# A change to a kernel

A Trainium2 kernel in raw Bass. Each change is traced through the code before it is run; then its result is given, and at the end why.

## The inputs

From the reference program:

~~~python
D_MODEL = 1024
BATCH = 1
SEQ = 256
DEPTH = 2
N_MEM = 256
D_FF = 2816
EPS = 1e-6
GLA_HEADS = 4
GLA_DK = D_MODEL // 2 // GLA_HEADS
GLA_DV = D_MODEL // GLA_HEADS
GLA_GATE_RANK = 16
GLA_GATE_TAU = 16.0
GLA_CHUNK = 64
MLA_HEADS = 8
MLA_Q_RANK = 384
MLA_KV_RANK = 256
MLA_NOPE = 128
MLA_ROPE = 64
MLA_DV = 128
ROPE_BASE = 10000.0
Q_BLOCK = 128
MEM_HEADS = 4
MEM_DH = 128
MEM_Q_WIDTH = MEM_HEADS * MEM_DH
MIX_WIDTH = D_MODEL + MEM_Q_WIDTH
GLA_WIDTHS = (GLA_HEADS * GLA_DK, GLA_HEADS * GLA_DK, GLA_HEADS * GLA_DV,
              GLA_GATE_RANK, GLA_HEADS * GLA_DV, MEM_Q_WIDTH)
GLA_IN = sum(GLA_WIDTHS)
GLA_SPLITS = tuple(int(c) for c in np.cumsum(GLA_WIDTHS)[:-1])
MLA_WIDTHS = (MLA_Q_RANK, MLA_KV_RANK, MLA_ROPE, MEM_Q_WIDTH)
MLA_IN = sum(MLA_WIDTHS)
MLA_SPLITS = tuple(int(c) for c in np.cumsum(MLA_WIDTHS)[:-1])
N_GLA = (DEPTH + 1) // 2
N_MLA = DEPTH // 2
HEAD_DIM = 64
N_TOK_HEADS = 12
N_KV_HEADS = 3
GQA_GROUP = N_TOK_HEADS // N_KV_HEADS
def setup_inputs(seed=0):
    out = dict(first_inputs(seed))
    for name, value in second_inputs(seed + 1).items():
        if name != "x":
            out[name + "_2"] = value
    return out
def setup_inputs(seed=0):
    import zlib
    import numpy as np
    out = dict(_drawn_inputs(seed))
    spreads = {}
    factors = {'ffn1_norm': 2.892,
     'ffn2_norm': 3.92,
     'mem_norm': 8.0,
     'memq_norm': 8.0,
     'memk_norm': 8.0,
     'gla_out_norm': 4.428,
     'mla_q_norm': 8.0,
     'mla_kv_norm': 7.179,
     'mla_qn_norm': 8.0,
     'mla_qr_norm': 8.0,
     'mla_kn_norm': 8.0,
     'mla_kr_norm': 8.0,
     'mem_norm_g_2': 6.487,
     'g_mix_post_2': 20.883,
     'attn_sink_2': 64.0,
     'qk_norm_g_2': 38.906,
     'g_ffn_pre_2': 10.334,
     'g_ffn_post_2': 22.27}
    for name, (base, spread) in spreads.items():
        noise = np.random.default_rng([zlib.crc32(name.encode()), seed]).standard_normal(out[name].shape)
        drawn = base * np.exp(spread * noise) if base else spread * noise
        out[name] = __import__('jax').numpy.asarray(drawn.astype(out[name].dtype))
    for name, factor in factors.items():
        out[name] = (out[name] * factor).astype(out[name].dtype)
    return out
~~~

## The kernel

This version passes the check below. Parts that the changes do not touch are left out, as marked.

~~~python
from contextlib import ExitStack
import numpy as np
import concourse.bass as bass
from concourse import mybir
ALU = mybir.AluOpType
ACT = mybir.ActivationFunctionType
F32 = mybir.dt.float32
F32R = mybir.dt.float32r
BF16 = mybir.dt.bfloat16
U32 = mybir.dt.uint32
AX_X = mybir.AxisListType.X
P = 128
S = 256
TT = S // P
# ... lines 15 to 26 left out
GH, GDK, GDV, GC, GTAU, GRANK = 4, 128, 256, 64, 16.0, 16
MH, NOPE, ROPE, MDV, QR, KVR = 8, 128, 64, 128, 384, 256
XH, XD = 4, 128
CW = QR + KVR + ROPE
CQ = 512
QH, KH, HD = 12, 3, 64
QW, KW, MW = QH * HD, KH * HD, 4 * HD
INW = QW + 2 * KW + MW
QKW = QW + KW
# ... lines 36 to 48 left out
HALF = [slice(0, 512), slice(512, D)]
# ... lines 50 to 55 left out
def constants():
    pos = np.arange(S)
    q, k = pos[:, None], pos[None, :]
    cm, sm = rotation(pos, ROPE, 10000.0)
# ... lines 60 to 73 left out
    at, n = {}, 0
    for name, a in parts.items():
        at[name] = (n, n + a.shape[1])
        n += a.shape[1]
    return at, np.concatenate([np.asarray(a, np.float32) for a in parts.values()], 1)
# ... lines 79 to 88 left out
ROW_AT = {"qr": 0, "kr": 64, "qk": 128, "sink": 256}
ROW_W = 256 + QH
def statistics():
    s = []
    for i in range(2):
# ... lines 94 to 96 left out
        else:
            s += [("memq1", "dve", TT * XH, XD), ("cq", "act", 2, QR), ("ckv", "act", 2, KVR),
                  ("kr", "act", 2, ROPE), ("memk1", "dve", TT * XH, XD), ("kn", "dve", TT * MH, NOPE),
                  ("qn", "dve", TT * MH, NOPE), ("qr", "dve", TT * MH, ROPE)]
# ... lines 101 to 109 left out
    at, col, index = {}, 0, {"act": 0, "dve": 0, "fold": 0}
    for n, (name, who, cols, mean) in enumerate(s):
        index[who] += 1
        at[name] = (n + 1, index[who], who, col, cols, mean)
# ... lines 114 to 116 left out
SQUARED = {name: TT * (n + 1) for n, name in enumerate(("memq0", "memq1", "memk1", "kn", "qn", "qr", "bq"))}
QUERY_SCALE = {"memq0": (XH, XD ** -0.5), "memq1": (XH, XD ** -0.5), "qn": (MH, (NOPE + ROPE) ** -0.5),
# ... lines 119 to 139 left out
class Pack:
    def __init__(self, w):
        self.w, self.units, self.turn = w, [], {}
    def rows(self, m, per=1):
        k, c = m.shape
        tiles = m.reshape(k // P, P, c)
        for a in range(0, k // P, per):
            u = np.zeros((P, UNIT), np.float32)
            for n, t in enumerate(tiles[a:a + per]):
# ... lines 149 to 191 left out
    def mla(self):
# ... lines 193 to 197 left out
        q = self.w["mla_w_uq"][0].reshape(QR, MH, NOPE + ROPE)
# ... lines 199 to 222 left out
def build(nc, units, x_in, mem_in, mem2_in, const_in, gain_in, row_in, alpha_in, out):
    NU = units.shape[0]
    with ExitStack() as ctx:
        def sb(name, shape, dt=F32):
            return ctx.enter_context(nc.sbuf_tensor(name, shape, dt))
        def sem(name):
            return ctx.enter_context(nc.semaphore(name))
        ps = ctx.enter_context(nc.psum_tensor("ps", [P, 8, 512], F32))
# ... lines 231 to 236 left out
        junk = sb("junk", [P, QR])
# ... lines 238 to 268 left out
        one = sb("one", [P, P], BF16)
# ... lines 270 to 294 left out
        mean_ready = sem("mean_ready")
        rstd_ready = sem("rstd_ready")
# ... lines 297 to 314 left out
        half_squared = sem("half_squared")
        sum_out = sem("sum_out")
        sum_out_act = sem("sum_out_act")
        sum_turned = sem("sum_turned")
        turned = sem("turned")
        turn_hi = sem("turn_hi")
        turn_taken = sem("turn_taken")
        evac_act = sem("evac_act")
        evac_dve = sem("evac_dve")
        x_ready = sem("x_ready")
        diag_ready = sem("diag_ready")
        lows_out = sem("lows_out")
        added_up = sem("added_up")
        scaled_ready = sem("scaled_ready")
        sum_done = sem("sum_done")
        sil_ready = sem("sil_ready")
        hid_ready = sem("hid_ready")
        hid_hi_ready = sem("hid_hi_ready")
        hid_lo_ready = sem("hid_lo_ready")
        score_done = sem("score_done")
        top_ready = sem("top_ready")
        exp_done = sem("exp_done")
        prob_ready = sem("prob_ready")
        probT_done = sem("probT_done")
        probT_ready = sem("probT_ready")
        head_done = sem("head_done")
        head_hi = sem("head_hi")
        head_lo = sem("head_lo")
# ... lines 343 to 348 stand in the diff
        pair_prob = sem("pair_prob")
        pair_turned = sem("pair_turned")
        pair_copied = sem("pair_copied")
        pair_out = sem("pair_out")
        pair_hi = sem("pair_hi")
        pair_lo = sem("pair_lo")
        gla_pe = sem("gla_pe")
        gla_act = sem("gla_act")
        gla_dve = sem("gla_dve")
        dve_step = sem("dve_step")
        act_step = sem("act_step")
        junked = sem("junked")
        out_landed = sem("out_landed")
        block = ctx.enter_context(nc.Block())
        G_Q, G_K, G_A, G_B, G_C, G_QI, G_KJ, G_QX, G_KD, G_V = (1024 * n for n in range(10))
        G_KDT, G_S, G_STATE, G_R = 0, 1024, 2048, 5120
        M_K, M_V, M_KT, M_QN, M_QR, M_QRT, M_KRT, M_TAB, M_KR2 = (0, 2048, 4096, 6144, 8192, 9216, 10240, 10496, 11008)
        B_P, B_QT, B_KD, B_KT, B_TAB, B_TMP = 0, 2816, 4352, 5120, 5888, 6400
        A_MEM = 9216
        def arena3(at, t, n):
            return at_arena(at, t * n).rearrange("p (t n) -> p t n", t=t)
        g_v, g_r = arena3(G_V, TT, 1024), arena3(G_R, TT, 1024)
        g_state = at_arena(G_STATE, 3072).rearrange("p (h n v) -> p h n v", h=GH, n=3)
        g_kdT = at_arena(G_KDT, 1024).rearrange("p (t h d) -> p t h d", t=TT, h=GH)
        g_sT = at_arena(G_S, 1024).rearrange("p (h t i) -> p h t i", h=GH, t=TT)
        g_qx = arena3(G_QX, GH, S)
        g_qx1 = at_arena(G_KD, 1024).rearrange("p (h e i) -> p h e i", h=GH, e=2)
        m_c = prob[:].rearrange("p n t s -> p (n t s)")[:, 0:TT * CW].rearrange("p (t n) -> p t n", t=TT)
        m_k, m_v, m_qn = (arena3(at, TT, 1024) for at in (M_K, M_V, M_QN))
# ... lines 378 to 383 stand in the diff
        square_q = vm
        b_p, b_qT, b_kT = arena3(B_P, TT, INW), arena3(B_QT, QH // 2, S), arena3(B_KT, KH, S)
        b_kd = at_arena(B_KD, TT * KH * 2 * HD).rearrange("p (t k e d) -> p t k e d", t=TT, k=KH, e=2)
        mem_x = arena3(A_MEM, KD, S)
        post_rows = arena3(0, TT, D)
        def turned_sum(k, end):
            if end == "post0":
                return ps[:, k % BANKS, (k // BANKS) * S:(k // BANKS + 1) * S]
            b = TURNED[end][k // 2]
            return ps[:, b, (k % 2) * S:(k % 2 + 1) * S]
        def bank_of(a, b):
            return a[:, 2 * b:2 * b + 2].rearrange("p k s -> p (k s)")
        def doubled(a):
            return a.unsqueeze(1).to_broadcast([P, 2, S])
        def peeled_chunks(m):
            return 8 if m == 0 else 4
        def memory_gain(m):
            return GAIN_AT["mem_norm"] + 8 * m if m < 2 else GAIN_AT["mem_norm_g_2"]
        km = qm
        def layer(a, b):
            return a[:, :, b * 256:(b + 1) * 256]
        def filled(banks, width):
            b = ps[:, banks[0]:banks[0] + len(banks), :].rearrange("p b c -> p (b c)")
            return b[:, 0:width]
        def memory_jobs(i):
            return [dict(q=[qmT[:, h, t * P:(t + 1) * P] for t in range(TT)], k=kmT[:, h, :], more=None,
                         v=[vm[:, t, h * XD:(h + 1) * XD] for t in range(TT)],
                         rows=(0, XD), kt=(ORDER_GLA, ORDER_MLA)[i].index(8 + h), causal=False, mask=None, sink=None,
                         rms=(f"memq{i}", h))
                    for h in range(XH)]
# ... lines 414 to 422 stand in the diff
            return jobs
        def gqa_jobs(b):
            jobs = []
            memory = []
            for h in range(4):
                r = slice(64 * (h % 2), 64 * (h % 2) + 64)
                memory.append(dict(q=[qmT[r, h // 2, t * P:(t + 1) * P] for t in range(TT)],
                                 k=kmT[r, 2 * b + h // 2, :], more=None,
                                 v=[vm[:, t, b * 256 + h * HD:b * 256 + (h + 1) * HD] for t in range(TT)],
                                 rows=(r.start, HD), kt=ORDER_GQA.index(QH // 2 + h // 2), causal=False, mask=None, sink=None,
                                 rms=None))
            for h in range(QH):
                r, g = slice(64 * (h % 2), 64 * (h % 2) + 64), h // (QH // KH)
                jobs.append(dict(q=[b_qT[r, h // 2, t * P:(t + 1) * P] for t in range(TT)], k=b_kT[r, g, :],
                                 more=None, v=[b_p[:, t, QKW + g * HD:QKW + (g + 1) * HD] for t in range(TT)],
                                 rows=(r.start, HD), kt=ORDER_GQA.index(h // 2), causal=False,
                                 mask=band if b == 0 else None,
                                 sink=row[:, ROW_AT["sink"] + h:ROW_AT["sink"] + h + 1] if b == 0 else None,
                                 minus_sink=minus_sink[:, h:h + 1], head=h,
                                 rms=("bq", h) if b == 1 else None))
            return memory + jobs
        def query_pairs():
            n = TT * MH * (ROPE // 2)
            flat = prob[:].rearrange("p n t s -> p (n t s)")
            return (m_qr.rearrange("p t (h e c) -> p t h e c", h=MH, e=2),
                    [flat[:, k * n:(k + 1) * n].rearrange("p (t h c) -> p t h c", t=TT, h=MH) for k in range(4)])
        def pair_scores(p):
            return ps[:, 2 * (p % 2):2 * (p % 2) + 2, :].rearrange("p e (t k) -> p e t k", t=TT)
# ... lines 451 to 457 left out
        def queries_of(job, k):
            return slice(k * P, S) if job["causal"] else slice(0, S)
# ... lines 460 to 464 left out
        def by_tile(a):
            return a.rearrange("p (t s) -> p t s", t=TT)
# ... lines 467 to 497 left out
        def _(pool):
# ... lines 499 to 501 left out
            class Stages:
# ... lines 503 to 521 left out
                def stats(self, *names):
                    for name in names:
                        n, index, who, col, cols, mean = STAT[name]
                        self.means += 1
                        pool.wait_ge(ss_act if who == "act" else ss_dve, index)
                        nc.gpsimd.tensor_scalar(means[:, col:col + cols], sums[:, col:col + cols], 1.0 / mean, EPS,
                                                ALU.mult, ALU.add).then_inc(mean_ready, 1)
                        pool.wait_ge(mean_ready, self.means)
                        nc.gpsimd.tensor_tensor(rstd[:, col:col + cols], means[:, col:col + cols],
                                                minus_half[:, 0:cols], ALU.pow).then_inc(rstd_ready, 1)
                        if name in QUERY_SCALE:
                            pool.wait_ge(rstd_ready, n)
                            if name == "qn":
                                nc.gpsimd.tensor_tensor(decay[:], stat(name, means), stat(name), ALU.mult
                                                        ).then_inc(ratio_ready, 1)
                                pool.wait_ge(ratio_ready, 1)
                            nc.gpsimd.tensor_scalar(stat(name, means), stat(name), QUERY_SCALE[name][1], None,
                                                    ALU.mult).then_inc(scale_ready, 1)
                        if name == "qr":
                            pool.wait_ge(rstd_ready, n)
                            nc.gpsimd.tensor_tensor(stat(name), stat(name), decay[:], ALU.mult
                                                    ).then_inc(ratio_ready, 1)
# ... lines 544 to 569 left out
                def end(self, end):
                    if end == "post0":
                        self.stats(*(f"{end}{t}" for t in range(TT)))
                    elif end.startswith(("post", "fpost")):
                        self.stats(f"{end}0")
# ... lines 575 to 579 left out
                        self.means += 1
                        pool.wait_ge(mean_ready, self.means)
                        pool.wait_ge(ss_act, index)
                        nc.gpsimd.tensor_tensor(means[:, col + 1:col + 2], sums[:, col + 1:col + 2], means[:, col:col + 1],
                                                ALU.add).then_inc(mean_ready, 1)
                        self.means += 1
                        pool.wait_ge(mean_ready, self.means)
                        nc.gpsimd.tensor_tensor(rstd[:, col:col + 1], means[:, col + 1:col + 2], minus_half[:, 0:1],
                                                ALU.pow).then_inc(rstd_ready, 1)
                def gla(self):
                    self.stats("memk0")
                    pool.wait_ge(q_out, 1)
                    pool.wait_ge(inv_ready, self.spreads)
                    q = at_arena(G_Q, 1024).rearrange("p (h s) -> p h s", h=GH)
                    nc.gpsimd.tensor_tensor(q, q, inv_rms.unsqueeze(1).to_broadcast([P, GH, S]), ALU.mult
                                            ).then_inc(q_scaled, 1)
                    self.stats("memq0")
                    self.band_mask()
                    pool.wait_ge(gla_dve, 6)
                    nc.gpsimd.memset(g_qx[:, :, 0:GC], 0.0).then_inc(queries_apart, 1)
                    pool.wait_ge(turned, 4)
                    nc.gpsimd.memset(at_arena(G_KD, 1024), 0.0).then_inc(zeroed, 1)
                    pool.wait_ge(zeroed, 1)
                    for e in range(2):
                        nc.gpsimd.tensor_scalar(g_qx1[:, :, e, e * GC:(e + 1) * GC],
                                                g_qx[:, :, P + e * GC:P + (e + 1) * GC], 1.0, None, ALU.mult
                                                ).then_inc(queries_apart, 1)
                    self.stats("gla0", "gla1")
# ... lines 608 to 614 stand in the diff
                    self.load_memory(mem2_in)
                def band_mask(self):
                    pool.wait_ge(params_landed, 48)
                    nc.gpsimd.memset(band[:], 0.0).then_inc(band_ready, 1)
                    pool.wait_ge(band_ready, 1)
                    nc.gpsimd.tensor_copy(band[:, 0, P:S], constant("band")[:, 0:P]).then_inc(band_ready, 1)
                    nc.gpsimd.tensor_copy(band[:, 1, 0:P], constant("band")[:, P:2 * P]).then_inc(band_ready, 1)
                    nc.gpsimd.tensor_copy(one[:], ident).then_inc(band_ready, 1)
                def rotate_queries(self):
                    v, products = query_pairs()
                    tabs = [m_tab[:, 0, k].unsqueeze(2).to_broadcast([P, TT, MH, ROPE // 2]) for k in range(4)]
                    tt = nc.gpsimd.tensor_tensor
                    pool.wait_ge(evac_act, QR_OUT)
                    pool.wait_ge(evac_dve, QR_OUT)
                    for k in range(4):
                        tt(products[k], v[:, :, :, k % 2, :], tabs[k], ALU.mult).then_inc(rotated, 1)
                def out(self, _n, end):
                    self.end(end)
                def gqa(self, b):
                    if b == 1:
                        self.stats("bk", "bq")
            model(Stages())
        @block.scalar
        def _(act):
            class Stages:
                u = used = 0
                g = th = 0
                xs = gu = jobs = steps = junked = ea = hs = folds = normeds = sums_ = 0
# ... lines 643 to 649 left out
                def split(self, n):
                    for _ in range(n):
# ... lines 652 to 657 left out
                        nc.scalar.activation(whi[:, u % RING, :], raw[:, u % RAW, :], ACT.Copy).then_inc(hi_ready, 1)
                        self.u += 1
                def take_hi(self, gains, dst):
                    for pair in pairs(list(enumerate(gains))):
                        self.g += 1
                        act.wait_ge(turned, self.g)
                        for n, (k, col) in enumerate(pair):
                            src = ps[:, 6 + (self.g - 1) % 2, n * S:(n + 1) * S]
                            scale = 1.0 if col is None else gain[:, col:col + 1]
                            ins = nc.scalar.activation(act_hi[:, dst + k, :], src, ACT.Copy, scale=scale)
                        ins.then_inc(turn_hi, 1)
                def squares(self, name, src):
                    for t, s_ in enumerate(src):
                        n, col = STAT[name][1], STAT[name][3]
                        self.square(s_, sums[:, col + t:col + t + 1], t == len(src) - 1)
                def square(self, src, total_, last):
                    if self.junked:
                        act.wait_ge(junked, self.junked)
                    ins = nc.scalar.activation(junk[:, 0:src.shape[-1]], src, ACT.Square, accum_out=total_)
# ... lines 677 to 681 left out
                def high(self, src, at, k):
                    nc.scalar.activation(act_hi[:, k, :], src, ACT.Copy, scale=gain[:, at:at + 1]).then_inc(norm_hi, 1)
                def x_tile(self, k):
                    if self.xs:
                        act.wait_ge(x_ready, KD * (self.xs - 1) + k + 1)
                    else:
                        act.wait_ge(x_landed[k // 2], 16)
                def x_here(self, b):
                    self.x_tile(2 * b + 1)
                def bank_squares(self, src, here, beside={}):
                    if self.folds:
                        act.wait_ge(fold_ready, self.folds)
                    self.folds += 1
                    for b in range(BANKS):
                        here(b)
                        nc.scalar.activation(sq[:, b], src(b), ACT.Square).then_inc(square_ready, 1)
                        self.split(beside.get(b, 0))
                def norm(self, name, g, k0, m=None, lowered=False):
                    at = GAIN_AT[g] + k0
                    start = self.u == 0
                    for k in range(KD):
                        self.x_tile(k)
                        self.high(x[:, k, :], at + k, k)
                        if start and k in (1, KD - 1):
                            self.split(1)
                    self.bank_squares(lambda b: bank_of(x, b), self.x_here, {1: 1, 3: 1} if start else {})
                def take(self, dsts):
                    for pair in pairs(dsts):
                        self.g += 1
                        act.wait_ge(turned, self.g)
                        for n, (d, col) in enumerate(pair):
                            src = ps[:, 6 + (self.g - 1) % 2, n * S:(n + 1) * S].rearrange("p (t s) -> p t s", t=TT)
# ... lines 714 to 719 stand in the diff
                    nc.scalar.activation(dst[:, 0, :], filled(banks[0], dst.shape[-1]), ACT.Copy,
                                         scale=stat(name)[:, 0:1]).then_inc(evac_act, 1)
                    self.ea += 1
                def squares_of(self, dst, src):
                    act.wait_ge(evac_dve, self.ea)
                    act.wait_ge(evac_act, self.ea)
                    for t in range(TT):
                        nc.scalar.activation(dst[:, t, 0:src.shape[-1]], src[:, t, :], ACT.Square
                                             ).then_inc(squared, 1)
                def norm_beside_keys(self, name, g, k0, m):
                    self.bank_squares(lambda b: bank_of(x, b), self.x_here)
                    self.split(2)
                    at = GAIN_AT[g] + k0
                    for k in range(KD):
                        self.high(x[:, k, :], at + k, k)
                    self.split(2)
                    self.evacuate(4, km, NARROW, f"mem{m}")
                def memory_keys(self, m):
                    self.g += 2
                def memory(self, m, half):
                    if half == 0:
                        act.wait_ge(mem_landed, 64 + 16 * m)
                        self.bank_squares(lambda b: bank_of(mem_x, b), lambda b: None)
                    at = memory_gain(m)
                    for k in range(4 * half, 4 * half + 4):
                        self.high(mem_x[:, k, :], at + k, MEM_SLOT + k)
                def ffn(self, name, g, k, end, m=None, low=None):
                    if self.u == 0:
                        act.dma_start(gain[:], gain_in).then_inc(first_landed, 16)
                        act.wait_ge(half_ready, 2)
                        self.step(nc.scalar.activation(junk[:, 0:1], ones[:, 0:1], ACT.Silu))
# ... lines 751 to 756 left out
                    def raise_hi(u, i):
                        act.wait_ge(raw_landed[u % RAW], i * (16 * RING // RAW) + 16 * (u // RAW + 1))
                        act.wait_ge(unit_used, i * RING + (u - RING + 1))
                        nc.scalar.activation(whi[:, u % RING, :], raw[:, u % RAW, :], ACT.Copy).then_inc(hi_ready, 1)
                    def chunk(c, i, splits):
                        n, bank = self.gu + c + 1, 4 + 2 * (c % 2)
                        act.wait_ge(unit_used, i * RING + (U0 + (2 * (c + 1) if c < 3 else 3 * c)))
                        nc.scalar.activation(gate_up_rms[:, c % 2], ps[:, bank:bank + 2, S:2 * S], ACT.Copy
# ... lines 765 to 773 left out
                        nc.scalar.activation(hid_hi[:, c % 2, :], hid[:, c % 2, :], ACT.Copy).then_inc(hid_hi_ready, 1)
# ... lines 775 to 798 left out
                def end(self, end):
                    self.xs += 1
                    if end.startswith(("post", "fpost")):
# ... lines 802 to 804 left out
                        if end == "post0":
# ... lines 806 to 812 left out
                            nc.scalar.activation(post_rows[:, 1, HALF[1]], ps_y[:, 1, HALF[1]], ACT.Copy,
# ... lines 814 to 824 left out
                        for t in range(TT):
                            act.wait_ge(rstd_ready, STAT[f"{end}{t}"][0])
                            nc.scalar.activation(post_rows[:, t, HALF[1]], ps_y[:, t, HALF[1]], ACT.Copy,
                                                 scale=stat(f"{end}{t}")[:, 0:1]).then_inc(sum_out_act, 1)
                def mean_square(self, dst, src, col, scale=D ** -0.5):
                    nc.scalar.activation(dst, src, ACT.Square, scale=scale, accum_out=sums[:, col:col + 1]
# ... lines 831 to 837 left out
                def gla(self):
# ... lines 839 to 847 left out
                    nc.scalar.activation(at_arena(G_Q, 1024), ps[:, 0:2, :].rearrange("p a b -> p (a b)"), ACT.Copy,
# ... lines 849 to 853 left out
                    for dst, src, sc in ((G_QI, G_A, 1), (G_KJ, G_A, -1), (G_QX, G_B, 1), (G_KD, G_C, 1)):
                        nc.scalar.activation(at_arena(dst, 1024), at_arena(src, 1024), ACT.Exp,
# ... lines 856 to 881 left out
                def mla(self):
# ... lines 883 to 886 left out
                    self.take([(by_tile(qmT[:, h, :]), GAIN_AT["memq_norm"] + 1) for h in range(XH)])
# ... lines 888 to 890 left out
                    self.take_hi([GAIN_AT["mla_q_norm"] + k for k in range(3)] + [GAIN_AT["mla_kv_norm"]], 0)
                    self.evacuate(2, m_c[:, :, CQ:CW], MIDDLE, "mix1")
                    self.split(1)
                    self.take_hi([GAIN_AT["mla_kv_norm"] + 1], 4)
                    self.split(1)
                    act.wait_ge(evac_dve, self.ea)
                    act.wait_ge(evac_act, self.ea)
                    self.squares("cq", [m_c[:, t, 0:QR] for t in range(TT)])
                    self.squares("ckv", [m_c[:, t, QR:QR + KVR] for t in range(TT)])
                    self.squares("kr", [m_c[:, t, QR + KVR:] for t in range(TT)])
                    self.split(1)
                    self.evacuate(4, km, NARROW, "mem1")
                    self.split(1)
                    act.wait_ge(ss_dve, STAT["memq1"][1])
                    self.squares_of(square_q, km)
                    self.split(1)
                    self.evacuate(2, m_k, WIDE, "ckv")
                    self.split(1)
                    self.squares_of(rows, m_k)
                    self.split(3)
                    self.evacuate(3, m_qn, CROSSED, "cq")
                    self.split(1)
                    act.wait_ge(ss_dve, STAT["kn"][1])
                    self.squares_of(rows, m_qn)
                    self.take([(kmT[:, h, :], GAIN_AT["memk_norm"] + 1) for h in range(XH)])
                    self.split(1)
                    self.evacuate(2, m_qr, MIDDLE, "cq")
                    self.split(1)
                    act.wait_ge(ss_dve, STAT["memk1"][1])
# ... lines 920 to 926 stand in the diff
                    self.take([(m_k[:, :, h * P:(h + 1) * P], at) for h in range(MH)])
                    self.split(1)
                    self.g += 2
                    def values():
                        self.evacuate(4, vm, NARROW, "mem1")
                        self.split(1)
                    self.attention(memory_jobs(1) + mla_jobs(), {2: values})
                def gqa(self, b):
                    rms = f"pre{b}"
                    self.split(8)
                    if b == 1:
                        self.take([(kmT[:, 2 + k, :], None) for k in range(2)])
                    self.evacuate(8, b_p[:, :, 0:QKW], WIDE, rms)
                    if b == 1:
                        self.squares_of(rows, b_p[:, :, 0:QKW])
                    self.split(3)
                    self.evacuate(4, b_p[:, :, QKW:INW], NARROW, rms)
                    self.split(2)
                    self.take([(by_tile(qmT[:, k, :]), None) for k in range(2)])
                    self.split(1)
                    self.step(nc.scalar.activation(junk[:, 0:1], ones[:, 0:1], ACT.Exp))
                    if b == 0:
                        self.evacuate(2, layer(km, 0), LOWER, "mem2")
                    self.take([(by_tile(b_qT[:, k, :]), None) for k in range(QH // 2)])
                    if b == 0:
                        self.take([(kmT[:, k, :], None) for k in range(2)])
                    if b == 0:
                        self.split(2)
                    self.take([(by_tile(b_kT[:, k, :]), None) for k in range(KH)])
                    self.pair_attention(gqa_jobs(b), lambda: self.evacuate(2, layer(vm, b), NARROW, "mem2"))
                def pair_attention(self, jobs, values):
                    n, base = len(jobs) // 2, self.pairs
                    for s in range(n + 4):
                        if s == 2:
                            values()
                        if 3 <= s < n + 3:
# ... lines 963 to 966 left out
                            nc.scalar.activation(probT[:].rearrange("p e k q -> p (e k q)"),
                                                 ps[:, 4:6, :].rearrange("p e n -> p (e n)"), ACT.Copy
# ... lines 969 to 988 left out
                def attention(self, jobs, beside={}):
                    n, base = len(jobs), self.jobs
                    for s in range(n + 5):
# ... lines 992 to 1006 left out
                        if 4 <= s < n + 4:
                            j = s - 4
                            act.wait_ge(probT_done, base + j + 1)
                            if jobs[j]["causal"]:
                                for k in range(TT):
                                    q = queries_of(jobs[j], k)
                                    ins = nc.scalar.activation(probT[:, j % 2, k, q],
                                                               ps[:, 4 + j % 2, k * S + q.start:k * S + q.stop],
                                                               ACT.Copy)
                            else:
                                ins = nc.scalar.activation(probT[:, j % 2, :, :].rearrange("p k q -> p (k q)"),
                                                           ps[:, 4 + j % 2, :], ACT.Copy)
# ... lines 1019 to 1021 left out
                        if s >= 5:
# ... lines 1023 to 1025 left out
                            nc.scalar.activation(act_hi[a:a + m, job["kt"], :], head_out(j, a, m),
                                                 ACT.Copy).then_inc(head_hi, 1)
# ... lines 1028 to 1030 left out
        def _(dve):
            V = nc.vector
            class Stages:
# ... lines 1034 to 1050 left out
                def take_lo(self, gains, dst):
                    for pair in pairs(list(enumerate(gains))):
# ... lines 1053 to 1055 left out
                        for n, (k, col) in enumerate(pair):
                            src = ps[:, 6 + (self.g - 1) % 2, n * S:(n + 1) * S]
                            ins = V.scalar_tensor_tensor(out=act_lo[:, dst + k, :], in0=src,
                                                         scalar=gain[:, col:col + 1],
                                                         in1=act_hi[:, dst + k, :].bitcast(F32),
                                                         op0=ALU.mult, op1=ALU.subtract)
                        ins.then_inc(turn_taken, 1)
                def take(self, dsts):
                    for pair in pairs(dsts):
                        self.g += 1
                        dve.wait_ge(turned, self.g)
                        for n, (d, col) in enumerate(pair):
                            src = ps[:, 6 + (self.g - 1) % 2, n * S:(n + 1) * S]
                            if col is None:
                                ins = V.tensor_copy(d, src)
                            else:
                                ins = V.tensor_scalar(d, src, gain[:, col:col + 1], None, ALU.mult)
                        ins.then_inc(turn_taken, 1)
# ... lines 1074 to 1110 left out
                def evacuate(self, units_, dst, banks, name):
                    self.projected(units_)
                    dve.wait_ge(rstd_ready, STAT[name][0])
                    V.tensor_scalar(dst[:, 1, :], filled(banks[1], dst.shape[-1]), stat(name)[:, 1:2], None, ALU.mult
# ... lines 1115 to 1120 left out
                def tables(self, tab, cos, sin, gains):
                    half = tab.shape[-1]
                    for q, at in enumerate(gains):
# ... lines 1124 to 1126 left out
                        for n, (a, b) in enumerate(((cos_, g1), (sin_, g2), (sin_, g1), (cos_, g2))):
# ... lines 1128 to 1136 left out
                def scale_heads(self, name, src, dst, heads, width):
                    n, _, _, col, cols, _ = STAT[name]
                    dve.wait_ge(rstd_ready, n)
                    for t in range(TT):
                        r = rstd[:, col + t * heads:col + (t + 1) * heads].unsqueeze(2).to_broadcast([P, heads, width])
                        ins = V.tensor_tensor(dst[:, t], src[:, t], r, ALU.mult)
# ... lines 1143 to 1164 left out
                def memory_keys(self, m):
                    self.take([(kmT[:, h, :], GAIN_AT["memk_norm"] + m if m < 2 else None) for h in range(XH)])
# ... lines 1167 to 1226 left out
                def end(self, end, low=None):
# ... lines 1228 to 1231 left out
                    if end.startswith(("post", "fpost")):
                        for t in range(TT):
                            w = slice(0, D) if end == "post0" and t == 0 else HALF[0]
# ... lines 1235 to 1269 left out
                def gla(self):
# ... lines 1271 to 1309 left out
                    for n, (dst, src) in enumerate(((G_QI, G_Q), (G_KJ, G_K), (G_QX, G_Q), (G_KD, G_K))):
                        dve.wait_ge(gla_act, 2 + n)
                        V.tensor_tensor(at_arena(dst, 1024), at_arena(dst, 1024), at_arena(src, 1024), ALU.mult
                                        ).then_inc(gla_dve, 1)
                        if dst == G_KJ:
# ... lines 1315 to 1322 left out
                    for e in range(2):
                        r = slice(e * GC, (e + 1) * GC)
                        mask = constant("tril")[r].bitcast(U32).unsqueeze(1).to_broadcast([GC, 8, GC])
                        own = g_sT[r].rearrange("p h t i -> p (h t) i")[:, :, e * GC:(e + 1) * GC]
                        ins = V.copy_predicated(own, mask, ps[r, 5, :].rearrange("p (m i) -> p m i", i=GC))
                    ins.then_inc(gla_dve, 1)
                    self.split(2)
                    for t in range(TT):
                        self.g += 1
                        dve.wait_ge(turned, self.g)
                        V.tensor_copy(g_kdT[:, t].rearrange("p h d -> p (h d)"),
                                      ps[:, 6 + (self.g - 1) % 2, :]).then_inc(turn_taken, 1)
                    self.split(4)
                    self.evacuate(8, g_v, WIDE, "mix0")
                    self.take([(qmT[:, h, :], GAIN_AT["memq_norm"]) for h in range(XH)])
# ... lines 1338 to 1354 left out
                    for t in range(TT):
                        n, _, _, col, _, _ = STAT[f"gla{t}"]
                        dve.wait_ge(rstd_ready, n)
                        for h in range(GH):
                            w = slice(h * GDV, (h + 1) * GDV)
# ... lines 1360 to 1384 left out
                def mla(self):
                    self.tables(m_tab, "cos_m", "sin_m", (ROW_AT["qr"], ROW_AT["kr"]))
# ... lines 1387 to 1391 left out
                    dve.wait_ge(squared, SQUARED["memq1"])
                    self.sums_of("memq1", square_q, XH)
# ... lines 1394 to 1404 left out
                    kr = m_c[:, :, QR + KVR:]
# ... lines 1406 to 1408 left out
                    dve.wait_ge(ss_act, STAT["kr"][1])
                    self.step(self.rotate(kr.rearrange("p t (h e c) -> p t h e c", h=1, e=2),
# ... lines 1411 to 1414 left out
                    self.evacuate(2, m_k, WIDE, "ckv")
                    dve.wait_ge(squared, SQUARED["memk1"])
                    self.sums_of("memk1", square_q, XH)
                    self.split(1)
                    dve.wait_ge(squared, SQUARED["kn"])
                    self.sums_of("kn", rows, MH)
                    self.split(2)
                    self.scale_memory_keys(1)
                    dve.wait_ge(rstd_ready, STAT["kr"][0])
                    for t in range(TT):
                        ins = V.tensor_scalar(m_kr2[:, t, :].rearrange("p (e w) -> p e w", e=2),
                                              kr[:, t].unsqueeze(1).to_broadcast([P, 2, ROPE]),
                                              stat("kr")[:, t:t + 1], None, ALU.mult)
                    ins.then_inc(rows_ready, 1)
                    self.evacuate(3, m_qn, CROSSED, "cq")
                    self.split(1)
                    kn = m_k.rearrange("p t (h w) -> p t h w", h=MH)
                    self.scale_heads("kn", kn, kn, MH, NOPE).then_inc(rows_ready, 1)
                    self.g += 2
                    self.split(1)
                    self.evacuate(2, m_qr, MIDDLE, "cq")
# ... lines 1436 to 1442 left out
                    self.evacuate(2, m_v, CROSSED, "ckv")
# ... lines 1444 to 1451 left out
                    self.scale_heads("qr", qr, qr, MH, ROPE).then_inc(rows_ready, 1)
                    def values():
                        self.take([(m_qrT[:, h, :], None) for h in range(MH // 2)])
# ... lines 1455 to 1458 left out
                def gqa(self, b):
# ... lines 1460 to 1483 left out
                    else:
# ... lines 1485 to 1487 left out
                        for n, (h0, h1) in enumerate(((0, QH), (QH, H))):
# ... lines 1489 to 1614 left out
        def _(pe):
            T = nc.tensor
            class Stages:
# ... lines 1618 to 1633 left out
                def turn(self, tiles):
                    for pair in pairs(tiles):
                        self.g += 1
                        if self.g > 2:
                            pe.wait_ge(turn_taken, self.g - 2)
                        for n, tile in enumerate(pair):
# ... lines 1640 to 1642 left out
                        ins.then_inc(turned, 1)
# ... lines 1644 to 1646 left out
                def all_taken(self):
                    pe.wait_ge(turn_taken, self.g)
# ... lines 1649 to 1743 left out
                def sum_unit(self, slot, hi, lo, first, last):
                    for b in range(BANKS):
                        for d in range(2):
                            w = slice((2 * b + d) * P, (2 * b + d + 1) * P)
# ... lines 1748 to 1754 left out
                def last_rows(self, units_):
                    known = {}
                    def part(t, n, u):
# ... lines 1758 to 1760 left out
                        q, w, o = slice(t * P, (t + 1) * P), HALF[n], ps_y[:, t, HALF[n]]
# ... lines 1762 to 1770 left out
                def sum_rows(self, slot, hi, lo, first, last, tiles=range(TT)):
                    for t in tiles:
                        q = slice(t * P, (t + 1) * P)
                        for n, w in enumerate(HALF):
# ... lines 1775 to 1782 left out
                def ffn(self, name, g, k_, end, m=None, low=None):
# ... lines 1784 to 1792 left out
                    def columns(slot, bank):
                        for k in range(KD):
                            w = slice(k * P, (k + 1) * P)
                            T.matmul(ps[:, bank, :], whi[:, slot, w], acts[:, k].rearrange("p e s -> p (e s)"),
                                     start=k == 0, stop=False)
                        for k in range(KD):
                            w = slice(k * P, (k + 1) * P)
# ... lines 1800 to 1802 left out
                    def first_chunk():
# ... lines 1804 to 1807 left out
                        def whole(n, part_, first, last):
                            for k in range(KD):
                                w, bank = slice(k * P, (k + 1) * P), 4 + n
# ... lines 1811 to 1827 left out
                        def part(n, k, hi):
                            w, bank = slice(k * P, (k + 1) * P), 4 + n
# ... lines 1830 to 1935 left out
                def gla(self):
                    pe.wait_ge(params_landed, 48)
                    self.all_taken()
                    def features(out_):
                        slot = self.unit()
                        for k in range(KD):
                            w = slice(k * P, (k + 1) * P)
# ... lines 1943 to 1978 left out
                    def decayed_keys():
                        pe.wait_ge(gla_dve, 7)
                        for t in range(TT):
                            self.g += 1
                            pe.wait_ge(turn_taken, self.g - 2)
# ... lines 1984 to 1986 left out
                            ins.then_inc(turned, 1)
                    self.project(range(KD), 1024, WIDE, taken=False, between={2: scores, 4: decayed_keys})
                    self.turn(turn_tiles(qm, XH))
                    def added(n):
                        pe.wait_ge(gla_dve, 8 + n)
                        t, e = n // 2, n % 2
                        rows_ = slice(e * GC, (e + 1) * GC)
# ... lines 1994 to 1999 left out
                    def read():
# ... lines 2001 to 2003 left out
                        for t in range(TT):
                            for h in range(GH):
                                w = slice(h * GDV, (h + 1) * GDV)
                                states = [(qx[:, h, 0:P], 0)] if t == 0 else [(g_qx1[:, h, e], 1 + e) for e in range(2)]
                                T.matmul(ps_y[:, t, w], g_sT[:, h, t, :], g_v[:, t, w], start=True, stop=False)
                                for m, (q, n) in enumerate(states):
# ... lines 2010 to 2025 left out
                def mla(self):
                    self.project(range(KD), 512, NARROW, 2, fresh=True,
                                 between={3: lambda: self.columns_of_fold(1, 6), 5: lambda: self.columns_of_fold(0, 7)})
                    queries = self.ea
                    pe.wait_ge(mean_cols, STAT["mix1"][1])
                    def memory_queries():
                        pe.wait_ge(evac_act, queries)
                        pe.wait_ge(evac_dve, queries)
                        self.turn(turn_tiles(qm, XH))
                    self.project(range(KD), CQ, LOWER, 2, taken=False, between={4: memory_queries})
                    self.latents_at = self.ea
                    def latents(k):
                        pe.wait_ge(evac_act, self.latents_at + k)
                        pe.wait_ge(evac_dve, self.latents_at + k)
                        if k == 0:
                            self.all_taken()
                            self.turn(turn_tiles(m_c, 4))
                        else:
                            self.turn([[m_c[:, t, CQ:CQ + P] for t in range(TT)]])
                    self.project(range(KD), CW - CQ, MIDDLE, 4, taken=False, between={4: lambda: latents(0)})
                    self.project(MEMORY, 512, NARROW, 2, taken=False, between={2: lambda: latents(1)})
                    self.project([3, 4], 1024, WIDE)
                    self.project([0, 1, 2], 1024, CROSSED)
                    self.project([0, 1, 2], 512, MIDDLE, 2, between={1: lambda: self.memory_keys(1)}, taken=False)
                    self.project([3, 4], 1024, CROSSED, taken=False)
                    def keys():
                        self.ready_rows(2)
                        self.all_taken()
                        self.turn([[m_kr2[:, t, :] for t in range(TT)]])
                        self.turn(turn_tiles(m_k, MH))
                    def position_free_queries():
                        self.turn(turn_tiles(m_qn, MH))
                    def rotated_queries():
                        self.ready_rows(1)
                        self.all_taken()
                        self.turn(turn_tiles(m_qr, MH // 2))
                    def first_scores():
                        for b in range(BANKS):
                            self.bank_free(b)
                        self.scores_of_jobs(memory_jobs(1), range(XH))
                    self.project(MEMORY, 512, NARROW, 2, taken=False,
                                 between={1: keys, 4: position_free_queries, 5: first_scores, 7: rotated_queries})
                    self.order = ORDER_MLA
                    self.attention(memory_jobs(1) + mla_jobs(), XH)
                def gqa(self, b):
                    jobs = gqa_jobs(b)
                    def memory_queries():
                        pe.wait_ge(evac_act, queries)
                        pe.wait_ge(evac_dve, queries)
                        self.turn([[b_p[:, t, QKW + KW + k * P:QKW + KW + (k + 1) * P] for t in range(TT)]
                                   for k in range(2)])
                    def memory_keys(keys_at):
                        pe.wait_ge(evac_act, keys_at)
                        pe.wait_ge(evac_dve, keys_at)
                        self.turn(turn_tiles(layer(km, b), 2))
                    def heads(first, last):
                        if first == 0:
                            self.ready_rows(1)
                        self.turn(turn_tiles(b_p, QH // 2)[first:last])
                    def head_keys():
                        self.turn([[b_kd[:, t, k].rearrange("p e d -> p (e d)") for t in range(TT)]
                                   for k in range(KH)])
                    def first_scores():
                        for p in range(BANKS):
                            self.bank_free(p)
# ... lines 2091 to 2168 left out
                def scores_of_jobs(self, jobs, some):
                    for j in some:
                        job = jobs[j]
                        for t in range(TT):
                            n_keys = keys_of(job, t)
                            scores = scores_of(job, j, t)
                            ins = T.matmul(scores, job["q"][t], job["k"][:, 0:n_keys], start=True,
                                           stop=job["more"] is None)
                            if job["more"] is not None:
                                ins = T.matmul(scores, job["more"][0][t], job["more"][1][:, 0:n_keys],
                                               start=False, stop=True)
                        ins.then_inc(score_done, 1)
                def attention(self, jobs, issued, beside={}):
                    n, base = len(jobs), self.jobs
                    self.done = {job["kt"]: (head_lo, base + j + 1) for j, job in enumerate(jobs)}
# ... lines 2184 to 2251 left out
~~~

## The check

Each version is built for the chip and then run in the instruction-level simulator with its race detector on. The run must end, and the outputs must be finite and agree with the reference within bounds. A version can fail by a data race, a semaphore race, a deadlock, NaN or inf, wrong values, a read of memory that it has not written, or a refusal by the build. The simulator fills memory that was never written with NaN and refuses most reads of bytes that still belong to an earlier tile. The race detector takes semaphore waits and drains, with what follows from them, as order. Queue order serves between TensorE's matmuls and transposes, except in the row-tile case below; on another engine it does not order a compute instruction's write after an earlier compute instruction's read, whatever the distance. It also counts as data races, when nothing orders them, two engines on one PSUM bank and 32-partition quadrant, reads included; two matmuls from different row tiles of one tiling mode into one bank and quadrant; and two Pool instructions in which different Q7 cores both read or both write the same 16 partitions, the cores being counted from each operand's start partition. A wait on an engine's compute instruction covers its earlier compute instructions. Most reads of SBUF or PSUM bytes last written under another tensor's name are refused, padding included.

## Change 1, to the kernel above

~~~diff
--- before.py
+++ after.py
@@ -343,6 +343,7 @@
         zeroed = sem("zeroed")
         queries_apart = sem("queries_apart")
         rotated = sem("rotated")
+        keys_padded = sem("keys_padded")
         pair_scored = sem("pair_scored")
         pair_top = sem("pair_top")
         pair_exp = sem("pair_exp")
@@ -378,6 +379,7 @@
         m_qr = arena3(M_QR, TT, MH * ROPE)
         m_kT, m_qrT, m_krT = arena3(M_KT, MH, S), arena3(M_QRT, MH // 2, S), at_arena(M_KRT, S)
         m_kr2 = arena3(M_KR2, TT, 2 * ROPE)
+        m_krTs = m_krT, junk[:, 0:S]
         m_tab = at_arena(M_TAB, 512).rearrange("p (q n t c) -> p q n t c", q=2, n=4, t=TT)
         QR_OUT = 5 + 7
         b_tab = at_arena(B_TAB, 512).rearrange("p (q n t c) -> p q n t c", q=2, n=4, t=TT)
@@ -414,9 +416,8 @@
         def mla_jobs():
             jobs = []
             for h in range(MH):
-                r = slice(64 * (h % 2), 64 * (h % 2) + 64)
                 jobs.append(dict(q=[m_k[:, t, h * P:(h + 1) * P] for t in range(TT)], k=m_kT[:, h, :],
-                                 more=([m_qrT[r, h // 2, t * P:(t + 1) * P] for t in range(TT)], m_krT[r, :]),
+                                 more=([m_qrT[:, h // 2, t * P:(t + 1) * P] for t in range(TT)], m_krTs[h % 2]),
                                  v=[m_v[:, t, h * MDV:(h + 1) * MDV] for t in range(TT)], rows=(0, MDV),
                                  kt=ORDER_MLA.index(h),
                                  causal=True, mask=constant("causal"), sink=None, rms=("qn", h)))
@@ -608,7 +609,10 @@
                     pool.wait_ge(head_lo, XH)
                     self.load_memory(mem_in)
                 def mla(self):
-                    self.stats("memq1", "cq", "ckv", "kr", "memk1", "kn")
+                    self.stats("memq1", "cq", "ckv", "kr")
+                    for dst in m_krTs:
+                        nc.gpsimd.memset(dst, 0.0).then_inc(keys_padded, 1)
+                    self.stats("memk1", "kn")
                     self.rotate_queries()
                     self.stats("qn", "qr")
                     pool.wait_ge(head_lo, 2 * XH + MH)
@@ -714,6 +718,14 @@
                             scale = 1.0 if col is None else gain[:, col:col + 1]
                             ins = nc.scalar.activation(d, src, ACT.Copy, scale=scale)
                         ins.then_inc(turn_taken, 1)
+                def take_key_halves(self):
+                    self.g += 1
+                    act.wait_ge(keys_padded, 2)
+                    act.wait_ge(turned, self.g)
+                    for e, dst in enumerate(m_krTs):
+                        own = slice(ROPE * e, ROPE * (e + 1))
+                        ins = nc.scalar.activation(dst[own, :], ps[own, 6 + (self.g - 1) % 2, 0:S], ACT.Copy)
+                    ins.then_inc(turn_taken, 1)
                 def evacuate(self, units_, dst, banks, name):
                     self.projected(units_)
                     act.wait_ge(rstd_ready, STAT[name][0])
@@ -920,7 +932,7 @@
                     self.squares_of(square_q, m_qr)
                     self.split(2)
                     self.evacuate(2, m_v, CROSSED, "ckv")
-                    self.take([(by_tile(m_krT), None)])
+                    self.take_key_halves()
                     self.take([(by_tile(m_kT[:, h, :]), GAIN_AT["mla_kn_norm"]) for h in range(MH)])
                     self.split(2)
                     at = GAIN_AT["mla_qn_norm"]
~~~

### Trace

1. Hunks in order.
 - New semaphore `keys_padded`.
 - New pair `m_krTs = m_krT, junk[:, 0:S]`: arena columns 10240..10495 and the first 256 of the 384 fp32 columns of `junk`.
 - `mla_jobs` uses all 128 rows of `m_qrT[:, h // 2, ...]` against `m_krTs[h % 2]`, in place of 64-row slices.
 - Pool `mla` runs stats up to "kr", two memsets, then stats "memk1", "kn".
 - ACT gains `take_key_halves`, reading bank 6 or 7, columns 0:256.
 - ACT `mla` calls it where `take([(by_tile(m_krT), None)])` stood.

2. Arithmetic. DVE writes `m_kr2[:, t, :]` as "(e w)" with e=2 from the same 64 rotated columns broadcast twice. After the PE turn, PSUM rows 0:64 and 64:128 both hold the rope key. For e=0, `own` is 0:64 and goes to `m_krT`; for e=1, `own` is 64:128 and goes to `junk`. Head 0 multiplies `m_qrT[:, 0]` (rows 0:64 head 0, rows 64:128 head 1) by `m_krTs[0]`, whose rows 64:128 are zero, so only head 0 remains. Head 3 takes `m_qrT[:, 1]` with `m_krTs[1]`: rows 64:128 remain, which is head 3. Head 7 takes index 3 and `m_krTs[1]`, likewise. No gain column was applied before (`None`), and none is now. The values agree.

3. Could a zero row meet NaN in the newly read query rows? Head 0 now reads the rows of head 1 as well. DVE `values` does `self.take([(m_qrT[:, h, :], None) for h in range(MH // 2)])`, and each copy writes all 128 partitions of one h. Whatever wait made rows 0:64 of h=0 ready made rows 64:128 ready too, since one instruction writes both. Zero times finite is zero.

4. Turn counters. The old `take` with one entry did `self.g += 1`, one wait on `turned`, one `turn_taken`. The new method does the same, with the increment on the second copy. PE turned `[[m_kr2...]]` as a single tile, which lands at n=0, columns 0:S of bank `6 + (self.g - 1) % 2`; the new read uses the same bank and columns. The next `take` of `m_kT` continues at g+1. Counters are unchanged.

5. Pool memset of `junk` against earlier ACT writes. ACT writes `junk` in `square`, with "cq", "ckv" and "kr" squared in that order. Pool's `stats` for "kr" does `pool.wait_ge(ss_act, index)`. The last square of "kr" is passed `True`; the increment line is left out, but `sums` for "kr" must be complete for the statistic, so the wait is taken to cover that instruction. It covers the earlier squares, "cq" included with its 384 columns. Ordered.

6. Does ACT write `junk` again between the memset and the PE reads? The printed ACT `mla` after "kr" has `split`, `evacuate`, `squares_of(square_q/rows, ...)`, `take_hi`/`take`, and then `take_key_halves`. `squares_of` writes `dst[:, t, ...]`, with `square_q = vm` or `rows`, not `junk`. The lines following the hunk take `m_kT`, then query tiles, then run `attention`. The Exp preload `self.step(nc.scalar.activation(junk[:, 0:1], ...))` is printed in `gqa` and in `ffn`, both outside this window. Part of ACT `attention` is left out; its printed copies go to `probT` and `act_hi`. Nothing printed overwrites column 0 of `junk`.

7. Does the next ACT write of `junk`, after `mla`, race with PE reads? ACT attention waits at `s - 4` for `probT_done` of each job up to the last. PE issues score matmuls before the corresponding probability transposes, and the Trainium skill (TensorE) states that matmuls start and complete in program order. So all reads of `junk` are finished before ACT leaves attention.

8. Pool memset of `m_krT` against earlier tenants of arena 10240..10495. `mem_x` spans 9216..11263, so chunk k=4 is exactly this range. ACT `memory(1, half)` reads it through `high` and `bank_squares`; DVE's low parts read it too. DVE `mla` begins with `self.tables(m_tab, ...)`, writing 10496..11007, chunks 5 and 6. For the earlier program to be sound those chunks had been read by ACT and DVE before that. ACT's highs go k=4, then 5, so chunk 4's read is also earlier. Pool first passes `ss_dve` for "memq1", which DVE raises in `sums_of("memq1", ...)` after the tables, and `ss_act` for "kr", late on ACT. Both readers precede the memset. `g_v`, the older tenant, was displaced by the `mem_in` DMA behind `head_lo`, before the memory reads.

9. Might a DVE temporary of the `kr` rotation share these bytes? The call's remaining operands are left out, so no guess is made. The printed map gives `M_KRT` its own 256 columns between `M_QRT` (ends 10240) and `M_TAB` (10496).

10. Order memset to copy to PE. Each memset does `.then_inc(keys_padded, 1)`; ACT does `act.wait_ge(keys_padded, 2)` before either copy. Two increments exist in total, both from Pool, and `mla` runs once (DEPTH 2), so exactly both meet the wait. PE must wait on `turn_taken` before further turns: `rotated_queries` calls `self.all_taken()`, whose count includes this g. That is a wait on the second ACT copy, which covers the first and, through ACT's wait, both memsets. The zero rows are therefore ordered before the score matmuls also.

11. Could the new wait deadlock? The memsets need only stats "memq1", "cq", "ckv", "kr". ACT has finished those squares long before `take_key_halves`, and DVE's "memq1" sum depends on ACT's `squares_of(square_q, qm)`, also earlier. Pool waits for nothing from ACT issued after the new wait. The "memk1", "kn" stats follow, with statistic order and `self.means` unchanged.

12. Pool pair rules. Both memsets start at partition 0, so core k handles the same 16 partitions in each. The later ones touch other tensors. No core conflict.

13. Legality. The ACT copy reads PSUM rows 64:128 and writes SBUF rows 64:128, fp32, starting at 64. The matmul contracts 128 rows from partition 0 in both operands; the first matmul of the group also does, so no two row tiles meet in one bank. `junk` is F32 by `sb`'s default, and 1024 bytes fit within 1536. `m_krTs[h % 2]` is 2-D, so `job["more"][1][:, 0:n_keys]` works. The names in `m_krTs` are defined before first use; PE reads `junk` bytes written as `junk`.

14. Reuse after. `load_memory(mem2_in)` waits `head_lo` at `2 * XH + MH` = 16, after all heads of `mla`, hence after PE reads of `m_krT`. PSUM banks 6/7 are freed by `turn_taken`, which follows both copies.

15. Weighing. No fault appears in printed lines. The riskiest new access is the use of `junk[:, 0:S]` as a matmul operand; it is closed in front by the `ss_act` wait in `stats("kr")` and behind by ACT's `probT_done` waits. The residue is unseen lines touching `junk` or the 256 arena columns. The forecast is that the version passes.

Verdict before the run: it passes the check (chance of passing: 85 in 100).

### Result

The version passed the check. It also gave the right result on a Trainium2 chip.

## Why change 1 passed

A near version failed with a data race:

~~~text
RaceCondition: Serialization hazard (Pool instruction with Q7 core 4 writing SBUF partitions 64-79 then Pool instruction with Q7 core 0 writing SBUF partitions 64-79): the earlier instruction is Pool instruction #54 and engine Pool is only synchronized with Pool instructions through #53 when the current instruction issues; two Q7 cores both reading, or both writing, the same 16 SBUF partitions at the same time can corrupt data and hang the Pool engine (seen on trn2 hardware). Make the Pool engine wait for the earlier instruction's completion before it issues the current one.
Earlier instruction:
[cut]
~~~

From that version to this one:

~~~diff
--- before.py
+++ after.py
@@ -611,7 +611,6 @@
                 def mla(self):
                     self.stats("memq1", "cq", "ckv", "kr")
-                    for e, dst in enumerate(m_krTs):
-                        other = slice(ROPE * (1 - e), ROPE * (2 - e))
-                        nc.gpsimd.memset(dst[other, :], 0.0).then_inc(keys_padded, 1)
+                    for dst in m_krTs:
+                        nc.gpsimd.memset(dst, 0.0).then_inc(keys_padded, 1)
                     self.stats("memk1", "kn")
                     self.rotate_queries()
@@ -722,4 +721,5 @@
                 def take_key_halves(self):
                     self.g += 1
+                    act.wait_ge(keys_padded, 2)
                     act.wait_ge(turned, self.g)
                     for e, dst in enumerate(m_krTs):
@@ -2069,5 +2069,4 @@
                         self.turn(turn_tiles(m_qn, MH))
                     def rotated_queries():
-                        pe.wait_ge(keys_padded, 2)
                         self.ready_rows(1)
                         self.all_taken()
~~~

The easiest place to break was Pool's new clearing of `m_krTs`. The passing code writes `nc.gpsimd.memset(dst, 0.0)` over all 128 partitions. The operand starts at partition 0, so core 4 serves partitions 64-79 there, as it does in a full-width `stats` instruction.

The near version cleared only `dst[other, :]`. For e=0, `other` is 64:128, and cores are counted from the start partition, so core 0 writes 64-79. The message pairs that with core 4 writing 64-79 in Pool instruction #54, with Pool synchronized only through #53. #54 is likely the `ALU.pow` write to `rstd` that ends `stats("kr")`. Nothing makes Pool wait for it before the memset. The two half memsets do not collide with each other on these partitions: the second covers 0:64. The deciding rule comes from the message and the stated check. Different tensors do not matter, only shared partitions that different cores both read or both write.

Full-width clearing also covers the rows that ACT copies into, so order is now needed before the copies. `act.wait_ge(keys_padded, 2)` gives it: two memsets, one increment each. Dropping that wait is not run.

The trace in hindsight. The forecast was right. Step 12 reached the deciding fact, "Both memsets start at partition 0", but compared the memsets mainly with each other. It never named the preceding `rstd` write, and its remark "The later ones touch other tensors" is no protection, since the rule counts partitions. Step 10 correctly closed the ACT order.

Step 6 is false in listing "`take_hi`/`take`" after "kr": both `take_hi` calls precede the squares, and only `take` calls follow. It also calls the write to `junk[:, 0:1]` in `ffn` an Exp preload; the printed line there uses `ACT.Silu`, and only the one in `gqa` uses `ACT.Exp`. The conclusion on `junk` stands.

Steps 5, 6, 7 and 9 rested partly on left-out lines (the `ss_act` increment, ACT attention, PE issue order, the rotation's operands), and step 8 on the earlier program being sound. The passing check settles those doubts for the simulator, and the chip run gave the right result.

To carry over. When a change adds a Pool instruction, compare its start partition with the unwaited Pool instructions before and after it, whatever tensors they write. When a clear is widened over rows another engine fills, check that the filler waits for it.
